# A change to a kernel

A Trainium2 kernel in Tile. Each change is traced through the code before it is run; then its result is given, and at the end why.

## The inputs

From the reference program:

~~~python
D_MODEL = 1024
BATCH = 1
SEQ = 1024
DEPTH = 1
CHUNK = 64
N_MIXERS = 2
HEAD_DIM = 64
N_HEADS = D_MODEL // HEAD_DIM
Q_BLOCK = 128
FOX_IN = 4 * D_MODEL + N_HEADS
D_FF = -(-8 * D_MODEL // (3 * 256)) * 256
DECAY_LORA = 64
AAA_LORA = 64
GATE_LORA = 128
N_FOX = (DEPTH + N_MIXERS - 1) // N_MIXERS
N_RWKV = DEPTH // N_MIXERS
DEEPNORM_ALPHA = (2 * DEPTH) ** 0.25
DEEPNORM_BETA = (8 * DEPTH) ** -0.25
LN_EPS = 1e-5
QK_EPS = 1e-6
GN_EPS = HEAD_DIM * 1e-5
FORGET_BIAS_INIT = 2.0
kernel_name = "fox_rwkv7_deepnorm_adaln_trunk"
_drawn_inputs = setup_inputs
def setup_inputs(seed: int = 0) -> dict:
    key = jax.random.key(seed)
    ks = iter(jax.random.split(key, 40))
    f32 = jnp.float32
    nrm = lambda shape, s: jax.random.normal(next(ks), shape, f32) * s
    D = D_MODEL
    fan = D ** -0.5
    fox_col_scale = jnp.ones((FOX_IN,), f32).at[2 * D:3 * D].set(DEEPNORM_BETA)
    rkv_scale = jnp.array([1.0, 1.0, DEEPNORM_BETA], f32).reshape(1, 3, 1, 1)
    return {
        "x": nrm((BATCH, SEQ, D), 1.0),
        "c": nrm((BATCH, D), 1.0),
        "ada_w": nrm((DEPTH, D, 6 * D), 0.5 * fan),
        "ada_b": nrm((DEPTH, 6 * D), 0.02),
        "ln_g": 1.0 + nrm((DEPTH, 2, D), 0.02),
        "ln_b": nrm((DEPTH, 2, D), 0.02),
        "ffn_w_in": nrm((DEPTH, D, 2 * D_FF), fan),
        "ffn_w_out": nrm((DEPTH, D_FF, D), D_FF ** -0.5 * DEEPNORM_BETA),
        "fox_w_in": nrm((N_FOX, D, FOX_IN), fan) * fox_col_scale,
        "fox_b_f": FORGET_BIAS_INIT + nrm((N_FOX, N_HEADS), 0.1),
        "fox_q_g": 1.0 + nrm((N_FOX, HEAD_DIM), 0.02),
        "fox_k_g": 1.0 + nrm((N_FOX, HEAD_DIM), 0.02),
        "fox_w_o": nrm((N_FOX, D, D), fan * DEEPNORM_BETA),
        "rwkv_mu": jax.random.uniform(next(ks), (N_RWKV, 6, D), f32, 0.0, 1.0),
        "rwkv_w_rkv": nrm((N_RWKV, 3, D, D), fan) * rkv_scale,
        "rwkv_w0": nrm((N_RWKV, D), 0.5),
        "rwkv_w1": nrm((N_RWKV, D, DECAY_LORA), fan),
        "rwkv_w2": nrm((N_RWKV, DECAY_LORA, D), 0.1 * DECAY_LORA ** -0.5),
        "rwkv_a0": nrm((N_RWKV, D), 0.1),
        "rwkv_a1": nrm((N_RWKV, D, AAA_LORA), fan),
        "rwkv_a2": nrm((N_RWKV, AAA_LORA, D), 0.1 * AAA_LORA ** -0.5),
        "rwkv_g1": nrm((N_RWKV, D, GATE_LORA), fan),
        "rwkv_g2": nrm((N_RWKV, GATE_LORA, D), GATE_LORA ** -0.5),
        "rwkv_k_k": 0.85 + nrm((N_RWKV, D), 0.05),
        "rwkv_k_a": 1.0 + nrm((N_RWKV, D), 0.05),
        "rwkv_r_k": nrm((N_RWKV, N_HEADS, HEAD_DIM), 0.1),
        "rwkv_lnx_g": 1.0 + nrm((N_RWKV, D), 0.02),
        "rwkv_lnx_b": nrm((N_RWKV, D), 0.02),
        "rwkv_w_o": nrm((N_RWKV, D, D), fan * DEEPNORM_BETA),
    }
def setup_inputs(seed=0):
    import zlib
    import numpy as np
    out = dict(_drawn_inputs(seed))
    spreads = {}
    factors = {'ada_b': 6.923, 'fox_b_f': 64.0, 'fox_q_g': 54.23, 'fox_k_g': 57.667}
    for name, (base, spread) in spreads.items():
        noise = np.random.default_rng([zlib.crc32(name.encode()), seed]).standard_normal(out[name].shape)
        drawn = base * np.exp(spread * noise) if base else spread * noise
        out[name] = __import__('jax').numpy.asarray(drawn.astype(out[name].dtype))
    for name, factor in factors.items():
        out[name] = (out[name] * factor).astype(out[name].dtype)
    return out
~~~

## The kernel

This version passes the check below.

~~~python
from contextlib import ExitStack
import concourse.bass as bass
import concourse.tile as tile
from concourse import mybir
from concourse.masks import make_identity
from concourse._compat import with_exitstack
F32 = mybir.dt.float32
F32R = mybir.dt.float32r
BF16 = mybir.dt.bfloat16
AF = mybir.ActivationFunctionType
ALU = mybir.AluOpType
AX = mybir.AxisListType
PSUM = bass.MemoryType.PSUM
P = 128
T = 1024
D = 1024
H = 16
HD = 64
DFF = 2816
KT = D // P
TT = T // P
NP = H // 2
ALPHA = 2.0 ** 0.25
LN_EPS = 1e-5
QK_EPS = 1e-6
NEG = -1.0e30
HALVES = (1, 0)
LAG = 2
GC = (1, 0, 3, 2, 1, 3, 2, 1, 2, 2, 5, 2)
def f32(ap):
    return ap.bitcast(F32)
def move(nc, dst, src):
    (nc.sync).dma_start(dst.bitcast(F32), src.bitcast(F32))
@with_exitstack
def fox_trunk_kernel(
    ctx: ExitStack,
    tc: tile.TileContext,
    x: bass.AP,
    c: bass.AP,
    ada_w: bass.AP,
    ada_b: bass.AP,
    ln_g: bass.AP,
    ln_b: bass.AP,
    ffn_w_in: bass.AP,
    ffn_w_out: bass.AP,
    fox_w_in: bass.AP,
    fox_b_f: bass.AP,
    fox_q_g: bass.AP,
    fox_k_g: bass.AP,
    fox_w_o: bass.AP,
    out: bass.AP,
):
    nc = tc.nc
    x2 = x[0]
    adaw = ada_w[0]
    win = fox_w_in[0]
    wo = fox_w_o[0]
    fwi = ffn_w_in[0]
    fwo = ffn_w_out[0]
    out2 = out[0]
    const = ctx.enter_context(tc.tile_pool(name="const", bufs=1))
    ident = const.tile([P, P], F32, name="ident")
    make_identity(nc, ident)
    identb = const.tile([P, P], BF16, name="identb")
    nc.vector.tensor_copy(identb, ident)
    maskb = const.tile([P, P], BF16, name="maskb")
    nc.gpsimd.memset(maskb, 0.0)
    nc.gpsimd.affine_select(
        out=maskb, in_=maskb, compare_op=ALU.is_ge, fill=NEG, base=0,
        pattern=[[-1, P]], channel_multiplier=1,
    )
    ones = const.tile([P, P], F32, name="ones")
    nc.vector.memset(ones, 1.0)
    nhalf = const.tile([P, 16], F32, name="nhalf")
    nc.vector.memset(nhalf, -0.5)
    psS = ctx.enter_context(tc.tile_pool(name="psS", bufs=1, space=PSUM, reuse_waits="tile"))
    ps_cm = tc.tile_pool(name="ps", bufs=1, space=PSUM, reuse_waits="tile")
    ps = ps_cm.__enter__()
    def bankS(name):
        return psS.tile([P, 2, 512], F32, name=name, tag="S", bufs=2)
    def bank(tag, name):
        return ps.tile([P, 512], F32, name=name, tag=tag, bufs=3 if tag == "T" else 1)
    dram = ctx.enter_context(tc.tile_pool(name="dram", bufs=1, space=bass.MemoryType.DRAM))
    nc.scalar.preload_act_table_set("natural_log_exp_and_others")
    pro_cm = tc.tile_pool(name="pro", bufs=1, side="right", reuse_waits="tile")
    pro = pro_cm.__enter__()
    rows_c = pro.tile([KT, P], F32, name="rows_c")
    nc.sync.dma_start(rows_c, c.rearrange("o (k p) -> (o k) p", p=P))
    rows_a = pro.tile([6 * KT, P], F32, name="rows_a")
    nc.sync.dma_start(rows_a, ada_b.rearrange("o (k p) -> (o k) p", p=P))
    tp = bank("T", "tp_c")
    nc.tensor.transpose(tp[:, 0:KT], rows_c, ident[:KT, :KT])
    craw = const.tile([P, KT], F32, name="craw")
    nc.vector.tensor_copy(craw, tp[:, 0:KT])
    cden = const.tile([P, KT], F32, name="cden")
    nc.scalar.activation(cden, craw, AF.Exp, scale=-1.0)
    nc.vector.tensor_scalar(cden, cden, 1.0, None, op0=ALU.add)
    nc.vector.reciprocal(cden, cden)
    ccol = const.tile([P, KT], F32, name="ccol")
    nc.vector.tensor_tensor(ccol, craw, cden, ALU.mult)
    tp = bank("T", "tp_ab")
    nc.tensor.transpose(tp[:, 0:48], rows_a, ident[:48, :48])
    bcol = const.tile([P, 48], F32, name="bcol")
    nc.vector.tensor_copy(bcol, tp[:, 0:48])
    sh1 = const.tile([P, KT], F32, name="sh1")
    sc1 = const.tile([P, KT], F32, name="sc1")
    gate1b = const.tile([P, D], F32, name="gate1b")
    gate2b = const.tile([P, D], F32, name="gate2b")
    colA = const.tile([P, KT], F32, name="colA")
    colB = const.tile([P, KT], F32, name="colB")
    hTp = ctx.enter_context(tc.tile_pool(name="hT", bufs=1, reuse_waits="tile"))
    hTh, hTl = [None, None], [None, None]
    for th in (1, 0):
        hTh[th] = hTp.tile([P, KT, 512], F32R, name=f"hTh{th}", tag=f"h{th}")
        hTl[th] = hTp.tile([P, KT, 512], F32R, name=f"hTl{th}", tag=f"l{th}")
    qs = [dram.tile([2, P, T], F32R, name=f"qs{p}") for p in range(NP)]
    ks = [dram.tile([2, P, T], F32R, name=f"ks{p}") for p in range(NP)]
    vs = [dram.tile([8, T, P], F32R, name=f"vs{i}") for i in range(2)]
    fq = dram.tile([H, 4, T], F32R, name="fq")
    fk = dram.tile([H, 4, T], F32R, name="fk")
    rs_d = [[dram.tile([8, P], F32, name=f"rsd{p}_{hf}") for hf in range(2)] for p in range(NP)]
    wt_cm = tc.tile_pool(name="wt", bufs=1, reuse_waits="tile")
    wt = wt_cm.__enter__()
    def split_w(src_ap, shape, raw_tag, tag, name, pool, raw_bufs, bufs, eng=None):
        raw = pool.tile(shape, F32, name=f"{name}r", tag=raw_tag, bufs=raw_bufs)
        nc.sync.dma_start(raw, src_ap)
        hi = pool.tile(shape, F32R, name=f"{name}h", tag=tag + "h", bufs=bufs)
        lo = pool.tile(shape, F32R, name=f"{name}l", tag=tag + "l", bufs=bufs)
        nc.scalar.copy(hi, raw)
        (eng or nc.vector).tensor_tensor(lo, raw, f32(hi), ALU.subtract)
        return hi, lo
    def load_chunk(col, name, pool_from=4):
        r = []
        for k2 in range(KT // 2):
            src = win[k2 * 256:(k2 + 1) * 256, col:col + 512].rearrange("(k p) e -> p k e", p=P)
            r.append(split_w(src, [P, 2, 512], "wr", "w", f"{name}_{k2}", wt, 3, 6,
                             nc.gpsimd if k2 >= pool_from else nc.vector))
        return r
    def mm3(acc, k, kn, lh, ll, rh, rl):
        nc.tensor.matmul(acc, lh, rh, start=(k == 0), stop=False)
        nc.tensor.matmul(acc, lh, rl, start=False, stop=False)
        nc.tensor.matmul(acc, ll, rh, start=False, stop=(k == kn - 1))
    def proj_mm(acc, tt, kt, w):
        th, o = divmod(tt, 4)
        wh, wl = w[kt // 2]
        mm3(acc, kt, KT, hTh[th][:, kt, o * P:(o + 1) * P], hTl[th][:, kt, o * P:(o + 1) * P],
            wh[:, kt % 2, :], wl[:, kt % 2, :])
    accS = [bankS("acc0_0"), bankS("acc0_1")]
    accs = [accS[0][:, 0, :], accS[0][:, 1, :], accS[1][:, 0, :], accS[1][:, 1, :]]
    accs += [bank("O", "acc0_4"), bank("T", "acc0_5")]
    w0, xks = [], {}
    def pro_ada(kt):
        aw = pro.tile([P, KT, 2, P], F32, name=f"aw{kt}", tag="aw", bufs=4)
        for n in range(2):
            nc.sync.dma_start(
                aw[:, :, n, :],
                adaw[:, n * D + kt * P:n * D + (kt + 1) * P].rearrange("(k p) m -> p k m", p=P),
            )
        xk = pro.tile([P, TT, P], F32, name=f"xk{kt}", tag="xk", bufs=4)
        nc.sync.dma_start(xk, x2[:, kt * P:(kt + 1) * P].rearrange("(t p) m -> p t m", p=P))
        xks[kt] = xk
        aa = pro.tile([P, 2, 2, P], F32, name=f"aa{kt}", tag="aa", bufs=2)
        for k in range(KT):
            a = aa[:, k % 2]
            if k < 2:
                nc.vector.tensor_scalar(a, aw[:, k], ccol[:, k:k + 1], None, op0=ALU.mult)
            else:
                nc.vector.scalar_tensor_tensor(a, aw[:, k], ccol[:, k:k + 1], a, op0=ALU.mult, op1=ALU.add)
        nc.vector.tensor_tensor(aa[:, 0], aa[:, 0], aa[:, 1], ALU.add)
        mp = bank("T", f"mp{kt}")
        for n in range(2):
            nc.tensor.matmul(mp[:, n:n + 1], aa[:, 0, n, :], ones[:, 0:1], start=True, stop=True)
        nc.vector.tensor_scalar(sh1[:, kt:kt + 1], mp[:, 0:1], bcol[:, kt:kt + 1], None, op0=ALU.add)
        nc.vector.tensor_scalar(sc1[:, kt:kt + 1], mp[:, 1:2], 1.0, bcol[:, 8 + kt:9 + kt],
                                op0=ALU.add, op1=ALU.add)
        if kt % 2 == 0:
            src = win[kt * P:(kt + 2) * P, 0:512].rearrange("(k p) e -> p k e", p=P)
            w0.append(split_w(src, [P, 2, 512], "wr", "w", f"q0_{kt // 2}", wt, 3, 6))
    pro_ada(0)
    pro_ada(1)
    for kt in range(KT):
        xk = xks[kt]
        if kt + 2 < KT:
            pro_ada(kt + 2)
        for th in range(2):
            xt = bank("T", f"xt{kt}_{th}")
            for i in range(4):
                nc.tensor.transpose(xt[:, i * P:(i + 1) * P], xk[:, th * 4 + i, :], ident)
            nc.scalar.activation(hTh[th][:, kt, :], xt, AF.Identity,
                                 scale=sc1[:, kt:kt + 1], bias=sh1[:, kt:kt + 1])
            h32 = pro.tile([P, 512], F32, name=f"h32_{kt}_{th}", tag="h32", bufs=3)
            nc.scalar.activation(h32, xt, AF.Identity,
                                 scale=sc1[:, kt:kt + 1], bias=sh1[:, kt:kt + 1])
            nc.gpsimd.tensor_tensor(hTl[th][:, kt, :], h32, f32(hTh[th][:, kt, :]), ALU.subtract)
        wh, wl = w0[kt // 2]
        for part in range(2):
            for tt, a in enumerate(accs):
                th, o = divmod(tt, 4)
                cs = slice(o * P, (o + 1) * P)
                if part == 0:
                    nc.tensor.matmul(a, hTh[th][:, kt, cs], wh[:, kt % 2, :], start=(kt == 0), stop=False)
                    nc.tensor.matmul(a, hTh[th][:, kt, cs], wl[:, kt % 2, :], start=False, stop=False)
                else:
                    nc.tensor.matmul(a, hTl[th][:, kt, cs], wh[:, kt % 2, :], start=False, stop=(kt == KT - 1))
    pro_cm.__exit__(None, None, None)
    ld0_cm = tc.tile_pool(name="ld0", bufs=1, side="right", reuse_waits="tile")
    ld = [ld0_cm.__enter__()]
    pv_cm = tc.tile_pool(name="pv", bufs=1, side="right", reuse_waits="tile")
    pv = pv_cm.__enter__()
    pw_cm = tc.tile_pool(name="pw", bufs=1, side="right", reuse_waits="tile")
    pw = pw_cm.__enter__()
    gcol = pw.tile([P, 2], F32, name="gcol")
    for i, g in enumerate((fox_q_g, fox_k_g)):
        for r in range(2):
            nc.sync.dma_start(gcol[r * HD:(r + 1) * HD, i:i + 1], g.rearrange("o d -> d o"))
    nc.vector.tensor_scalar(gcol[:, 0:1], gcol[:, 0:1], HD ** -0.5, None, op0=ALU.mult)
    bf = pw.tile([H, 1], F32, name="bf")
    nc.sync.dma_start(bf, fox_b_f.rearrange("o h -> h o"))
    xh = {}
    def qk_norm(acc, tt, nm):
        sq = pw.tile([P, 8, HD], F32, name=f"sq{nm}{tt}", tag="sq", bufs=2)
        a3 = acc.rearrange("p (h d) -> p h d", d=HD)
        nc.scalar.activation(sq, a3, AF.Square)
        ms = pw.tile([P, 8], F32, name=f"ms{nm}{tt}", tag="ms", bufs=2)
        nc.vector.tensor_reduce(ms, sq, axis=AX.X, op=ALU.add)
        nc.vector.tensor_scalar(ms, ms, 1.0 / HD, QK_EPS, op0=ALU.mult, op1=ALU.add)
        ri = pw.tile([P, 8], F32, name=f"ri{nm}{tt}", tag="ri", bufs=2)
        nc.gpsimd.tensor_tensor(ri, ms, nhalf[:, 0:8], ALU.pow)
        qn = pw.tile([P, 8, HD], F32, name=f"qn{nm}{tt}", tag="qn", bufs=7)
        nc.vector.tensor_tensor(qn, a3, ri.unsqueeze(2).to_broadcast([P, 8, HD]), ALU.mult)
        xh[nm, tt] = qn
    def qk_store(nm, ci, th):
        gi, dst = (0, qs) if nm[0] == "q" else (1, ks)
        g = gcol[:, gi:gi + 1]
        for p2 in range(2):
            st = bankS(f"st{nm}{th}{p2}")
            for i in range(4):
                qn = xh[nm, th * 4 + i].rearrange("p h d -> p (h d)")
                for k in range(2):
                    pr = p2 * 2 + k
                    nc.tensor.transpose(st[:, k, i * P:(i + 1) * P], qn[:, pr * P:(pr + 1) * P], ident)
            hi = pw.tile([P, 2, 512], F32R, name=f"qh{nm}{th}{p2}", tag="qth", bufs=1)
            lo = pw.tile([P, 2, 512], F32R, name=f"ql{nm}{th}{p2}", tag="qtl", bufs=1)
            nc.scalar.activation(hi, st, AF.Copy, scale=g)
            nc.vector.scalar_tensor_tensor(lo, st, g, f32(hi), op0=ALU.mult, op1=ALU.subtract)
            for k in range(2):
                d = dst[ci * 4 + p2 * 2 + k]
                for part, tl in ((0, hi), (1, lo)):
                    move(nc, d[part, :, th * 512:(th + 1) * 512], tl[:, k, :])
    def v_store(acc, tt, ci):
        vt = pv.tile([P, 4, 4, HD], F32R, name=f"vt{ci}{tt}", tag="vt", bufs=2)
        a4 = acc.rearrange("p (a b d) -> p a b d", b=2, d=HD)
        nc.scalar.copy(vt[:, :, 0::3, :], a4)
        nc.vector.tensor_tensor(vt[:, :, 1:3, :], a4, f32(vt[:, :, 0::3, :]), ALU.subtract)
        move(
            nc, vs[ci][:, tt * P:(tt + 1) * P, :].rearrange("h p e -> p h e"),
            vt.rearrange("p a b d -> p (a b d)").rearrange("p (h e) -> p h e", e=P),
        )
    def forget():
        wfr = pw.tile([P, KT, H], F32, name="wfr")
        nc.sync.dma_start(wfr, win[:, 3 * D:3 * D + H].rearrange("(k p) h -> p k h", p=P))
        wf = pw.tile([P, KT, 48], F32R, name="wf")
        nc.vector.memset(f32(wf), 0.0)
        nc.scalar.copy(wf[:, :, 0:H], wfr)
        nc.vector.tensor_tensor(wf[:, :, 32:48], wfr, f32(wf[:, :, 0:H]), ALU.subtract)
        onesr = pw.tile([H, 512], F32R, name="onesr")
        nc.vector.tensor_scalar(onesr, ones[:H, 0:1].to_broadcast([H, 512]), 1.0, None, op0=ALU.mult)
        prev = []
        def half(th):
            a = bank("T", f"fa{th}")
            for kt in range(KT):
                nc.tensor.matmul(a[:48, :], wf[:, kt, :], hTh[th][:, kt, :], start=(kt == 0), stop=False)
                nc.tensor.matmul(a[:48, :], wf[:, kt, :], hTl[th][:, kt, :], start=False, stop=(kt == KT - 1))
            def tl(nm, dt=F32):
                return pw.tile([H, 512], dt, name=f"{nm}{th}", tag=nm, bufs=1)
            t0 = tl("f0")
            nc.scalar.copy(t0, a[32:48, :])
            z = tl("f1")
            nc.vector.scalar_tensor_tensor(z, a[:H, :], bf[:, 0:1], t0, op0=ALU.add, op1=ALU.add)
            az = tl("f2")
            nc.vector.scalar_tensor_tensor(az, z, -1.0, z, op0=ALU.mult, op1=ALU.max)
            e = tl("f0")
            nc.scalar.activation(e, az, AF.Exp, scale=-1.0)
            w = tl("f2")
            nc.vector.tensor_scalar(w, e, 1.0, None, op0=ALU.add)
            lw = tl("f3")
            nc.scalar.activation(lw, w, AF.Ln)
            d = tl("f4")
            nc.vector.scalar_tensor_tensor(d, w, 1.0, e, op0=ALU.subtract, op1=ALU.subtract)
            nc.vector.reciprocal(w, w)
            nc.vector.tensor_tensor(d, d, w, ALU.mult)
            nc.vector.tensor_tensor(d, d, lw, ALU.subtract)
            lf = tl("f3")
            nc.vector.scalar_tensor_tensor(lf, z, 0.0, d, op0=ALU.min, op1=ALU.add)
            F = pw.tile([H, 512], F32, name=f"F{th}", tag=f"F{th}")
            nc.vector.tensor_tensor_scan(F, ones[:H, 0:1].to_broadcast([H, 512]), lf,
                                         prev[0][:, 511:512] if prev else 0.0, op0=ALU.mult, op1=ALU.add)
            prev.append(F)
            if th:
                warm = pw.tile([H, 1], F32, name="warm")
                nc.scalar.activation(warm, F[:, 511:512], AF.Tanh)
            Fh, Fl = tl("f0", F32R), tl("f2", F32R)
            nc.scalar.copy(Fh, F)
            nc.vector.tensor_tensor(Fl, F, f32(Fh), ALU.subtract)
            nh, nl = tl("f4", F32R), tl("f1", F32R)
            nc.vector.tensor_scalar(nh, f32(Fh), -1.0, None, op0=ALU.mult)
            nc.vector.tensor_scalar(nl, f32(Fl), -1.0, None, op0=ALU.mult)
            cs = slice(th * 512, (th + 1) * 512)
            for r in range(2):
                move(nc, fq[:, r, cs], onesr)
                move(nc, fk[:, 2 + r, cs], onesr)
            move(nc, fq[:, 2, cs], Fh)
            move(nc, fq[:, 3, cs], Fl)
            move(nc, fk[:, 0, cs], nh)
            move(nc, fk[:, 1, cs], nl)
        return half
    def out_bank(tt, name):
        return bank("O" if tt % 4 == 3 else "T", name)
    def chunk(kind, nm, ci, w, pre=(), side=None):
        for tt in range(TT):
            if tt < len(pre):
                acc = pre[tt]
            else:
                acc = out_bank(tt, f"{nm}acc{tt}")
                for kt in range(KT):
                    proj_mm(acc, tt, kt, w)
            if kind == "v":
                v_store(acc, tt, ci)
            else:
                qk_norm(acc, tt, nm)
            for f in later.pop(0, []):
                f()
            if side and tt in side:
                side[tt]()
            if kind == "qk" and tt % 4 == 3:
                later.setdefault(3 if tt < len(pre) else 2, []).append(lambda th=tt // 4: qk_store(nm, ci, th))
            for k in sorted(later):
                later.setdefault(k - 1, []).extend(later.pop(k))
    later = {}
    cols = {n: pw.tile([P, KT], F32, name=f"c{n}") for n in (3, 4)}
    def ada_piece(n, half):
        col = n * D + half * 512
        acc = pw.tile([P, 512], F32, name=f"ar{n}{half}", tag="ar", bufs=2)
        for k2 in range(KT // 2):
            raw = pw.tile([P, 2, 512], F32, name=f"aw2_{n}{half}{k2}", tag="aw2", bufs=2)
            nc.sync.dma_start(raw, adaw[k2 * 256:(k2 + 1) * 256, col:col + 512]
                              .rearrange("(k p) e -> p k e", p=P))
            for k in range(2):
                kk = k2 * 2 + k
                if kk == 0:
                    nc.vector.tensor_scalar(acc, raw[:, k], ccol[:, 0:1], None, op0=ALU.mult)
                else:
                    nc.vector.scalar_tensor_tensor(acc, raw[:, k], ccol[:, kk:kk + 1], acc,
                                                   op0=ALU.mult, op1=ALU.add)
        def finish():
            b = bank("T", f"arp{n}{half}")
            if n in (2, 5):
                dst = gate1b if n == 2 else gate2b
                abr = pw.tile([P, 512], F32, name=f"abr{n}{half}", tag="F1")
                nc.sync.dma_start(abr, ada_b[:, col:col + 512].to_broadcast([P, 512]))
                nc.tensor.matmul(b, ones, acc, start=True, stop=True)
                nc.vector.tensor_tensor(dst[:, half * 512:(half + 1) * 512], b, abr, ALU.add)
            else:
                for i in range(4):
                    nc.tensor.matmul(b[:, i:i + 1], acc[:, i * P:(i + 1) * P], ones[:, 0:1],
                                     start=True, stop=True)
                nc.vector.tensor_tensor(cols[n][:, half * 4:half * 4 + 4], b[:, 0:4],
                                        bcol[:, n * 8 + half * 4:n * 8 + half * 4 + 4], ALU.add)
        later.setdefault(3, []).append(finish)
    def ln1_cols():
        rows_l = pw.tile([2 * KT, P], F32, name="rows_l")
        nc.sync.dma_start(rows_l[0:8, :], ln_g[0, 0:1].rearrange("o (k p) -> (o k) p", p=P))
        nc.sync.dma_start(rows_l[8:16, :], ln_b[0, 0:1].rearrange("o (k p) -> (o k) p", p=P))
        b = bank("T", "lnp")
        nc.tensor.transpose(b[:, 0:16], rows_l, ident[:16, :16])
        nc.vector.tensor_scalar(cols[4], cols[4], 1.0, None, op0=ALU.add)
        nc.vector.tensor_tensor(colA, b[:, 0:8], cols[4], ALU.mult)
        nc.vector.tensor_tensor(colB, b[:, 8:16], cols[4], ALU.mult)
        nc.vector.tensor_tensor(colB, colB, cols[3], ALU.add)
    def piece(n, half):
        return lambda: ada_piece(n, half)
    def load(h):
        pr, s = divmod(h, 2)
        pool = ld[s]
        qa = pool.tile([P, T], F32R, name=f"qa{h}", tag="qa")
        ka = pool.tile([P, T], F32R, name=f"ka{h}", tag="ka")
        qb = pool.tile([68, T], F32R, name=f"qb{h}", tag="qb")
        kb = pool.tile([68, T], F32R, name=f"kb{h}", tag="kb")
        va = pool.tile([P, TT, P], F32R, name=f"va{h}", tag="va")
        rows = slice(s * HD, (s + 1) * HD)
        for r in range(2):
            move(nc, qa[r * HD:(r + 1) * HD, :], qs[pr][r, rows, :])
            move(nc, ka[r * HD:(r + 1) * HD, :], ks[pr][0, rows, :])
        move(nc, qb[0:HD, :], qs[pr][0, rows, :])
        move(nc, qb[HD:68, :], fq[h])
        move(nc, kb[0:HD, :], ks[pr][1, rows, :])
        move(nc, kb[HD:68, :], fk[h])
        move(nc, va, vs[h // 8][h % 8].rearrange("(k p) e -> p k e", p=P))
        return qa, qb, ka, kb, va
    gws = {}
    def gate_raw(pr):
        raw = ld[0].tile([P, KT, P], F32, name=f"wor{pr}", tag="owr", bufs=1)
        nc.sync.dma_start(raw, win[:, 3 * D + H + pr * P:3 * D + H + (pr + 1) * P]
                          .rearrange("(k p) e -> p k e", p=P))
        gws[pr] = [raw]
    wk0 = load_chunk(D, "k0", 1)
    chunk("qk", "q0", 0, w0, accs)
    wv0 = load_chunk(2 * D, "v0")
    chunk("qk", "k0", 0, wk0)
    wq1 = load_chunk(512, "q1")
    fh = forget()
    chunk("v", "v0", 0, wv0, side={1: piece(2, 0), 3: lambda: fh(0), 4: piece(2, 1), 6: lambda: fh(1)})
    wk1 = load_chunk(D + 512, "k1")
    chunk("qk", "q1", 1, wq1, side={1: piece(3, 0), 5: piece(3, 1)})
    wv1 = load_chunk(2 * D + 512, "v1")
    chunk("qk", "k1", 1, wk1, side={1: piece(4, 0), 5: piece(4, 1)})
    first = load(0)
    gate_raw(0)
    chunk("v", "v1", 1, wv1, side={0: piece(5, 0), 2: piece(5, 1), 5: ln1_cols})
    for k in sorted(later):
        for f in later.pop(k):
            f()
    pw_cm.__exit__(None, None, None)
    pv_cm.__exit__(None, None, None)
    wt_cm.__exit__(None, None, None)
    y_cm = tc.tile_pool(name="yp", bufs=1, side="right", reuse_waits="tile")
    yp = y_cm.__enter__()
    y32 = yp.tile([P, NP, T], F32, name="y32")
    at_cms = []
    def right(name):
        cm = tc.tile_pool(name=name, bufs=1, side="right", reuse_waits="tile")
        at_cms.append(cm)
        return cm.__enter__()
    a_o, ld1, a_p, a_t, at = [right(f"at_{n}") for n in "olptx"]
    ld.append(ld1)
    def scores(h, tl, lcs, probs):
        qa, qb, ka, kb, _ = tl
        s = h % 2
        def product(j, o, c0, w):
            q = slice(j * P, (j + 1) * P)
            nc.tensor.matmul(o, qa[:, q], ka[:, c0:c0 + w], start=True, stop=False)
            nc.tensor.matmul(o, qb[:, q], kb[:, c0:c0 + w], start=False, stop=True)
        def softmax(j, view, diag, pv, axis):
            hf, jj = divmod(j, 4)
            nc.vector.tensor_tensor(diag, diag, maskb, ALU.add)
            nm = at.tile([P, 1], F32, name=f"nm{h}_{j}", tag="nm", bufs=8)
            nc.vector.tensor_reduce(nm, view, axis=axis, op=ALU.max, negate=True)
            nc.scalar.activation(pv, view, AF.Exp, bias=nm, accum_out=lcs[hf][:, s * 4 + jj:s * 4 + jj + 1])
        for j in (4, 5, 6, 7):
            w = (j + 1) * P // 2
            st = bankS(f"s{h}_{j}")
            pt = a_p.tile([P, 2 * w], F32, name=f"p{h}_{j}", tag=f"p{j}", bufs=2)
            probs[j] = pt
            product(j, st[:, 0, 0:w], 0, w)
            yield
            product(j, st[:, 1, 0:w], w, w)
            softmax(j, st[:, :, 0:w], st[:, 1, w - P:w], pt.rearrange("p (a b) -> p a b", a=2), AX.XY)
            yield
        for j in (0, 2):
            st = bankS(f"s{h}_{j}")
            pt = a_p.tile([P, (2 * j + 3) * P], F32, name=f"p{h}_{j}", tag=f"p{j}", bufs=2)
            for i in range(2):
                probs[j + i] = pt[:, i * (j + 1) * P:]
                product(j + i, st[:, i, 0:(j + i + 1) * P], 0, (j + i + 1) * P)
                if i == 0:
                    yield
            for i in range(2):
                L = (j + i + 1) * P
                softmax(j + i, st[:, i, 0:L], st[:, i, L - P:L], probs[j + i][:, 0:L], AX.X)
            yield
    def values(h, tl, probs):
        va = tl[4]
        s = h % 2
        os_ = {}
        def product(hf, kbk, c0, ph, pl):
            nkb = 4 * (hf + 1)
            if kbk == 0:
                os_[hf] = bank("O", f"o{h}_{hf}")
            o = os_[hf]
            nc.tensor.matmul(o[:, c0:], va[:, kbk, :], ph[:, c0:], start=(kbk == 0), stop=False)
            nc.tensor.matmul(o[:, c0:], va[:, kbk, :], pl[:, c0:], start=False, stop=(kbk == nkb - 1))
            if kbk == nkb - 1:
                mine = slice(s * HD, (s + 1) * HD)
                other = slice((1 - s) * HD, (2 - s) * HD)
                tmp = at.tile([P, 512], F32, name=f"yt{h}_{hf}", tag="yt", bufs=1)
                nc.scalar.copy(tmp[mine, :], o[other, :])
                nc.vector.tensor_tensor(y32[mine, h // 2, hf * 512:(hf + 1) * 512], o[mine, :], tmp[mine, :],
                                        ALU.add)
                if s:
                    gate(h // 2, hf)
        for hf in HALVES:
            for kbk in range(4 * (hf + 1)):
                j0 = max(kbk - 4 * hf, 0)
                tb = bank("T", f"t{h}_{hf}_{kbk}")
                for jj in range(j0, 4):
                    nc.tensor.transpose(tb[:, jj * P:(jj + 1) * P],
                                        probs[hf * 4 + jj][:, kbk * P:(kbk + 1) * P], ident)
                c0 = j0 * P
                ph = a_t.tile([P, 512], F32R, name=f"ph{h}_{hf}_{kbk}", tag="ph", bufs=4)
                pl = a_t.tile([P, 512], F32R, name=f"pl{h}_{hf}_{kbk}", tag="pl", bufs=4)
                nc.scalar.copy(ph[:, c0:], tb[:, c0:])
                nc.vector.tensor_tensor(pl[:, c0:], tb[:, c0:], f32(ph[:, c0:]), ALU.subtract)
                while wait and len(wait) >= LAG + (wait[0][1][1] == 0):
                    f, a = wait.pop(0)
                    f(*a)
                wait.append((product, (hf, kbk, c0, ph, pl)))
                yield
    def gate_weights(pr, part):
        raw = gws[pr][0][:, part * 4:part * 4 + 4, :]
        wh = a_o.tile([P, 4, P], F32R, name=f"woh{pr}{part}", tag=f"owh{part}", bufs=1)
        wl = a_o.tile([P, 4, P], F32R, name=f"wol{pr}{part}", tag=f"owl{part}", bufs=1)
        nc.scalar.copy(wh, raw)
        nc.vector.tensor_tensor(wl, raw, f32(wh), ALU.subtract)
        gws[pr].append((wh, wl))
    def gates():
        gate_weights(0, 0)
        for pr in range(NP):
            gate_weights(pr, 1)
            for hf in HALVES:
                a = bank("T", f"og{pr}_{hf}")
                for kt in range(KT):
                    if hf == HB and kt == 5 and pr + 1 < NP:
                        gate_raw(pr + 1)
                        gate_weights(pr + 1, 0)
                    wh, wl = gws[pr][1 + kt // 4]
                    for n, (l, r) in enumerate(((wh, hTh), (wl, hTh), (wh, hTl))):
                        nc.tensor.matmul(a, l[:, kt % 4, :], r[hf][:, kt, :], start=(kt == 0 and n == 0),
                                         stop=(kt == KT - 1 and n == 2))
                        if kt == KT - 1 and n == 2:
                            sg = at.tile([P, 512], F32, name=f"sg{pr}_{hf}", tag="sg", bufs=2)
                            nc.scalar.activation(sg, a, AF.Tanh, scale=0.5)
                            nc.gpsimd.tensor_scalar(sg, sg, 0.5, 0.5, op0=ALU.mult, op1=ALU.add)
                            sgs[pr, hf] = sg
                        yield
    def inverse_sums(pr, hf, lc):
        rc = at.tile([P, 8], F32, name=f"rc{pr}_{hf}", tag="rc", bufs=2)
        nc.vector.reciprocal(rc, lc)
        tb = bank("T", f"rt{pr}_{hf}")
        nc.tensor.transpose(tb[:8, 0:P], rc, ident)
        rr = at.tile([8, P], F32, name=f"rr{pr}_{hf}", tag="rr", bufs=2)
        nc.vector.tensor_copy(rr, tb[:8, 0:P])
        nc.sync.dma_start(rs_d[pr][hf], rr)
        lb = at.tile([P, 512], F32, name=f"lb{pr}_{hf}", tag="lb", bufs=2)
        rsrc = rs_d[pr][hf].rearrange("(s j) p -> s (j p)", s=2)
        for s in range(2):
            nc.sync.dma_start(lb[s * HD:(s + 1) * HD, :], rsrc[s:s + 1, :].to_broadcast([HD, 512]))
        return lb
    def gate(pr, hf):
        lbs = state[pr][1]
        nc.gpsimd.tensor_tensor(lbs[hf], lbs[hf], sgs[pr, hf], ALU.mult)
        y = y32[:, pr, hf * 512:(hf + 1) * 512]
        nc.gpsimd.tensor_tensor(y, y, lbs[hf], ALU.mult)
    h2h, h2l = [None, None], [None, None]
    HA, HB = HALVES
    def open_h2(hf, pool, tags):
        h2h[hf] = pool.tile([P, KT, 512], F32R, name=f"h2h{hf}", tag=tags[0])
        h2l[hf] = pool.tile([P, KT, 512], F32R, name=f"h2l{hf}", tag=tags[1])
    def wo_weights(hf, cc, raws):
        cs = slice(cc * 256, (cc + 1) * 256)
        w = []
        for k4 in range(2):
            nm = f"wo{hf}{cc}{k4}"
            pool, tag, n = raws[k4]
            raw = pool.tile([P, 4, 256], F32, name=f"{nm}r", tag=tag, bufs=n)
            nc.sync.dma_start(raw, wo[k4 * 512:(k4 + 1) * 512, cs].rearrange("(k p) e -> p k e", p=P))
            if cc % 2 == 0:
                wh, wl = [ld[0].tile([P, 4, 256], F32R, name=nm + n, tag=("qa", "ka", "qb", "kb")[k4 * 2 + i])
                          for i, n in enumerate("hl")]
            else:
                wh, wl = [wow.tile([P, 4, 256], F32R, name=nm + n, tag="w" + n, bufs=2) for n in "hl"]
            nc.scalar.copy(wh, raw)
            nc.vector.tensor_tensor(wl, raw, f32(wh), ALU.subtract)
            w.append((wh, wl))
        return w
    def split_y(hf, pr, yh, yl, eng):
        y = y32[:, pr, hf * 512:(hf + 1) * 512]
        nc.scalar.copy(yh[:, pr, :], y)
        eng.tensor_tensor(yl[:, pr, :], y, f32(yh[:, pr, :]), ALU.subtract)
    def run(g, n=1):
        for _ in range(n):
            next(g, None)
    state = {}
    def start(h):
        pr = h // 2
        if h % 2 == 0:
            state[pr] = {hf: at.tile([P, 8], F32, name=f"lc{pr}_{hf}", tag="lc", bufs=4) for hf in HALVES}, {}
        tl, probs = (load(h) if h else first), {}
        return tl, probs, scores(h, tl, state[pr][0], probs)
    sgs, gg = {}, gates()
    cur, wait = start(0), []
    run(cur[2], 12)
    for h in range(H):
        pr = h // 2
        nxt = start(h + 1) if h + 1 < H else None
        v = values(h, cur[0], cur[1])
        for step in range(12):
            if h % 2 and step in (2, 4):
                hf = HALVES[step // 2 - 1]
                state[pr][1][hf] = inverse_sums(pr, hf, state[pr][0][hf])
            if h == H - 1:
                if step == 1:
                    open_h2(HB, hTp, (f"h{HA}", f"l{HA}"))
                    yh, yl = h2h[HB], h2l[HB]
                if 2 <= step < 2 + NP - 1:
                    split_y(HA, step - 2, yh, yl, nc.gpsimd)
                if step == 6:
                    wo_first = wo_weights(HA, 0, ((ld[0], "owr", 1), (ld[0], "va", 1)))
            run(gg, GC[step])
            run(v)
            if nxt:
                run(nxt[2])
        cur = nxt
    for f, a in wait:
        f(*a)
    for cm in reversed(at_cms):
        cm.__exit__(None, None, None)
    accs2 = {}
    for hf, tag in ((HA, "h"), (HB, "l")):
        accs2[hf] = hTp.tile([P, 4, D], F32, name=f"acc{hf}", tag=f"{tag}{HB}")
    open_h2(HA, ctx.enter_context(tc.tile_pool(name="h2p", bufs=1, reuse_waits="tile")), ("h", "l"))
    def row(tt):
        return accs2[tt // 4][:, tt % 4, :]
    def ln_stats(pool, st, name):
        mv = pool.tile([P, 2], F32, name=f"mv{name}", tag="mv", bufs=2)
        nc.vector.bn_aggr(mv, st)
        ve = pool.tile([P, 1], F32, name=f"ve{name}", tag="ve", bufs=2)
        nc.vector.tensor_scalar(ve, mv[:, 1:2], LN_EPS, None, op0=ALU.add)
        rstd = pool.tile([P, 1], F32, name=f"rstd{name}", tag="rstd", bufs=2)
        nc.gpsimd.tensor_tensor(rstd, ve, nhalf[:, 0:1], ALU.pow)
        return mv, rstd
    def norm1(sts, hf, pool):
        for i in range(4):
            tt = hf * 4 + i
            mv, rstd = ln_stats(pool, sts[i], f"a{tt}")
            nc.vector.tensor_scalar(row(tt), row(tt), mv[:, 0:1], rstd[:, 0:1],
                                    op0=ALU.subtract, op1=ALU.mult)
    def ffn_in(hf, pool, tag, n, k2s):
        for k2 in k2s:
            sp = bankS(f"h2t{hf}{k2}")
            for k in range(2):
                for i in range(4):
                    kt = k2 * 2 + k
                    nc.tensor.transpose(sp[:, k, i * P:(i + 1) * P],
                                        row(hf * 4 + i)[:, kt * P:(kt + 1) * P], ident)
            for k in range(2):
                kt = k2 * 2 + k
                b = sp[:, k, :]
                nc.scalar.activation(h2h[hf][:, kt, :], b, AF.Identity,
                                     scale=colA[:, kt:kt + 1], bias=colB[:, kt:kt + 1])
                h32 = pool.tile([P, 512], F32, name=f"h32b{hf}{kt}", tag=tag, bufs=n)
                nc.scalar.activation(h32, b, AF.Identity,
                                     scale=colA[:, kt:kt + 1], bias=colB[:, kt:kt + 1])
                nc.vector.tensor_tensor(h2l[hf][:, kt, :], h32, f32(h2h[hf][:, kt, :]), ALU.subtract)
    wor_cm, wow_cm, wop_cm = [tc.tile_pool(name=n, bufs=1, side="right", reuse_waits="tile")
                              for n in ("wor", "wow", "wop")]
    wor, wow, wop = wor_cm.__enter__(), wow_cm.__enter__(), wop_cm.__enter__()
    yh0 = wop.tile([P, KT, 512], F32R, name="yh")
    yl0 = wop.tile([P, KT, 512], F32R, name="yl")
    stats = {}
    for hf in HALVES:
        sts = stats[hf] = [None] * 4
        for i in range(4):
            tt = hf * 4 + i
            nc.sync.dma_start(row(tt), x2[tt * P:(tt + 1) * P, :])
        if hf == HA:
            split_y(HA, NP - 1, yh, yl, nc.vector)
        else:
            yh, yl = yh0, yl0
        for cc in range(4):
            cs = slice(cc * 256, (cc + 1) * 256)
            w = wo_first if hf == HA and cc == 0 else wo_weights(hf, cc, ((wor, "wr", 2),) * 2)
            if hf == HA and cc:
                for pr in range((cc - 1) * 3, min(cc * 3, NP)):
                    split_y(HB, pr, yh0, yl0, nc.vector)
            for i in range(4):
                tt = hf * 4 + i
                a = out_bank(i, f"wa{tt}_{cc}")[:, 0:256]
                for kt in range(KT):
                    wh, wl = w[kt // 4]
                    mm3(a, kt, KT, yh[:, kt, i * P:(i + 1) * P], yl[:, kt, i * P:(i + 1) * P],
                        wh[:, kt % 4, :], wl[:, kt % 4, :])
                tmp = wop.tile([P, 256], F32, name=f"zt{tt}_{cc}", tag="zt", bufs=2)
                nc.vector.tensor_tensor(tmp, a, gate1b[:, cs], ALU.mult)
                nc.vector.scalar_tensor_tensor(row(tt)[:, cs], row(tt)[:, cs], ALPHA, tmp,
                                               op0=ALU.mult, op1=ALU.add)
                if cc == 0:
                    sts[i] = wop.tile([P, 4, 6], F32, name=f"st{tt}", tag="st", bufs=5)
                nc.vector.bn_stats(sts[i][:, cc, :], row(tt)[:, cs])
            if hf == HB and cc == 0:
                ffn_in(HA, wop, "h32", 1, range(4))
        norm1(sts, hf, wop)
    for cm in (wop_cm, wow_cm, wor_cm, y_cm, ld0_cm, ps_cm):
        cm.__exit__(None, None, None)
    ps2 = ctx.enter_context(tc.tile_pool(name="ps2", bufs=1, space=PSUM, reuse_waits="tile"))
    fpa = ctx.enter_context(tc.tile_pool(name="fpa", bufs=1, side="right", reuse_waits="tile"))
    fpb = ctx.enter_context(tc.tile_pool(name="fpb", bufs=1, side="right", reuse_waits="tile"))
    fp = ctx.enter_context(tc.tile_pool(name="fp", bufs=1, side="right", reuse_waits="tile"))
    NF = DFF // P
    def load_win(ff):
        w = []
        for n in range(2):
            col = n * DFF + ff * P
            raw = fpa.tile([P, KT, P], F32, name=f"wi{ff}{n}r", tag="wir", bufs=2)
            nc.sync.dma_start(raw, fwi[:, col:col + P].rearrange("(k p) e -> p k e", p=P))
            hi = (fpb if ff % 2 else fpa).tile([P, KT, P], F32R, name=f"wi{ff}{n}h", tag="wih", bufs=2)
            lo = (fpb if ff % 2 else fpa).tile([P, KT, P], F32R, name=f"wi{ff}{n}l", tag="wil", bufs=2)
            nc.scalar.copy(hi, raw)
            nc.vector.tensor_tensor(lo, raw, f32(hi), ALU.subtract)
            w.append((hi, lo))
        return w
    def hidden(ff, hf, w, uh, ul, mid=None):
        g = ps2.tile([P, 512], F32, name=f"g{ff}{hf}", tag="g", bufs=2)
        u = ps2.tile([P, 512], F32, name=f"u{ff}{hf}", tag="u", bufs=2)
        for a, (wh, wl) in ((g, w[0]), (u, w[1])):
            if mid and a is u:
                mid()
            for kt in range(KT):
                mm3(a, kt, KT, wh[:, kt, :], wl[:, kt, :], h2h[hf][:, kt, :], h2l[hf][:, kt, :])
        sl = fpa.tile([P, 512], F32, name=f"sl{ff}{hf}", tag="sl", bufs=2)
        nc.scalar.activation(sl, g, AF.Silu)
        u32 = fpa.tile([P, 512], F32, name=f"u32{ff}{hf}", tag="u32", bufs=2)
        nc.vector.tensor_tensor(u32, sl, u, ALU.mult)
        nc.scalar.copy(uh, u32)
        nc.vector.tensor_tensor(ul, u32, f32(uh), ALU.subtract)
    def load_wout(ff):
        raw = fp.tile([P, D], F32, name=f"wq{ff}r", tag="wqr", bufs=1)
        nc.sync.dma_start(raw, fwo[ff * P:(ff + 1) * P, :])
        nc.vector.tensor_tensor(raw, raw, gate2b, ALU.mult)
        hi, lo = [fp.tile([P, D], F32R, name=f"wq{ff}{n}", tag="wq" + n, bufs=4)
                  for n in "hl"]
        nc.scalar.copy(hi, raw)
        nc.vector.tensor_tensor(lo, raw, f32(hi), ALU.subtract)
        return hi, lo
    groups = [2] * 9 + [4]
    g0 = 0
    for G in groups:
        last = g0 + G == NF
        us = [[None, None] for _ in range(G)]
        for i0 in range(0, G, 2):
            ws = [load_win(g0 + i0 + i) for i in range(2)]
            for hf in HALVES:
                for i in range(2):
                    ff = g0 + i0 + i
                    uh, ul = [fp.tile([P, 512], F32R, name=f"u{n}{ff}{hf}", tag="u" + n, bufs=8) for n in "hl"]
                    hidden(ff, hf, ws[i], uh, ul, None if ff != 1 or hf == HB else
                           lambda: ffn_in(HB, fpa, "u32", 2, range(2, 4)))
                    if ff == 0 and hf == HA:
                        ffn_in(HB, fpa, "u32", 2, range(2))
                    us[i0 + i][hf] = (uh, ul)
        if g0 == 0:
            for n, src in enumerate((ln_g, ln_b)):
                gb = fp.tile([P, D], F32, name=f"gb{n}", tag="wq" + "hl"[n], bufs=4)
                nc.sync.dma_start(gb, src[0, 0:1].to_broadcast([P, D]))
                nc.scalar.mul(gb, gb, ALPHA)
                for tt in range(TT):
                    eng = nc.vector
                    eng.tensor_tensor(row(tt), row(tt), gb, ALU.mult if n == 0 else ALU.add)
        wq = [load_wout(g0 + i) for i in range(G)]
        if last:
            lnr = []
            for n, src in enumerate((ln_g, ln_b)):
                t = fpa.tile([P, D], F32, name=f"ln2_{n}", tag="wir", bufs=2)
                nc.sync.dma_start(t, src[0, 1:2].to_broadcast([P, D]))
                lnr.append(t)
        tiles = [hf * 4 + o for hf in HALVES for o in range(4)]
        for tt in tiles:
            hf, o = divmod(tt, 4)
            end = last and tt == tiles[-1]
            cuts = [(0, 512), (512, 768), (768, 896), (896, 1024)] if end else [(0, 512), (512, 1024)]
            st = fp.tile([P, 4, 6], F32, name=f"st2_{tt}", tag="st2", bufs=2) if last else None
            a = row(tt)
            if last and o % 2:
                ys = [ps2.tile([P, 512], F32, name=f"y{g0}_{tt}{cc}", tag="gu"[cc % 2], bufs=2)[:, 0:c1 - c0]
                      for cc, (c0, c1) in enumerate(cuts)]
            else:
                y = bankS(f"y{g0}_{tt}").rearrange("p a b -> p (a b)")
                ys = [y[:, c0:c1] for c0, c1 in cuts]
            for cc, (c0, c1) in enumerate(cuts):
                cs = slice(c0, c1)
                for i in range(G):
                    uh, ul = us[i][hf]
                    wh, wl = wq[i]
                    mm3(ys[cc], i, G, uh[:, o * P:(o + 1) * P], ul[:, o * P:(o + 1) * P], wh[:, cs], wl[:, cs])
                todo = range(len(cuts)) if cc else ()
                for k in () if not last else (cc,) if o % 2 else todo:
                    ks = slice(*cuts[k])
                    nc.vector.tensor_tensor(a[:, ks], ys[k], a[:, ks], ALU.add)
                    nc.vector.bn_stats(st[:, k, :], a[:, ks])
            if not last:
                nc.vector.tensor_tensor(a, y, a, ALU.add)
                continue
            mv, rstd = ln_stats(fp, st[:, 0:len(cuts), :], f"b{tt}")
            rows = slice(tt * P, (tt + 1) * P)
            parts = ((0, 640), (640, D)) if end else ((0, D),)
            for n in range(2):
                for c0, c1 in parts:
                    b = a[:, c0:c1]
                    nc.vector.scalar_tensor_tensor(b, b, (mv, rstd)[n][:, 0:1], lnr[n][:, c0:c1],
                                                   op0=(ALU.subtract, ALU.mult)[n], op1=(ALU.mult, ALU.add)[n])
                    if n:
                        nc.sync.dma_start(out2[rows, c0:c1], b)
        g0 += G
_INS = ["x", "c", "ada_w", "ada_b", "ln_g", "ln_b", "ffn_w_in", "ffn_w_out", "fox_w_in", "fox_b_f",
        "fox_q_g", "fox_k_g", "fox_w_o"]
_OUTS = [((1, 1024, 1024), "float32")]
_BACC = {"dynamic_dma_scratch_size": 1024}
def kernel(**inputs):
    import numpy as _np
    import concourse.bacc as _bacc
    import concourse.tile as _tile
    from concourse import mybir as _mybir
    from concourse.bass_utils import run_bass_kernel_spmd as _run
    nc = _bacc.Bacc("TRN2", target_bir_lowering=False, num_devices=1, **_BACC)
    arrays, args = {}, []
    for name in _INS:
        a = _np.ascontiguousarray(inputs[name])
        arrays[f"in_{name}_dram"] = a
        args.append(nc.dram_tensor(f"in_{name}_dram", a.shape, _mybir.dt.from_np(a.dtype), kind="ExternalInput").ap())
    for i, (shape, dtype) in enumerate(_OUTS):
        dt = _mybir.dt.from_np(_np.dtype(dtype))
        args.append(nc.dram_tensor(f"out_{i}_dram", shape, dt, kind="ExternalOutput").ap())
    with _tile.TileContext(nc) as tc:
        fox_trunk_kernel(tc, *args)
    r = _run(nc, [arrays], core_ids=[0])
    got = tuple(r.results[0][f"out_{i}_dram"] for i in range(len(_OUTS)))
    return got[0]
~~~

## The check

Each version is built for the chip and then run in the instruction-level simulator with its race detector on. The run must end, and the outputs must be finite and agree with the reference within bounds. A version can fail by a data race, a semaphore race, a deadlock, NaN or inf, wrong values, a read of memory that it has not written, or a refusal by the build. The simulator fills memory that was never written with NaN and refuses most reads of bytes that still belong to an earlier tile. Tile gives a tile its slot at its first write; tiles of one tag take their slots in the order in which the code first writes them, while other ready work may be reordered; a deadlock over slots is found when the kernel is built.

## Change 1, to the kernel above

~~~diff
--- before.py
+++ after.py
@@ -147,51 +147,72 @@
             wh[:, kt % 2, :], wl[:, kt % 2, :])
     accS = [bankS("acc0_0"), bankS("acc0_1")]
     accs = [accS[0][:, 0, :], accS[0][:, 1, :], accS[1][:, 0, :], accS[1][:, 1, :]]
-    accs += [bank("O", "acc0_4"), bank("T", "acc0_5")]
-    w0, xks = [], {}
-    def pro_ada(kt):
-        aw = pro.tile([P, KT, 2, P], F32, name=f"aw{kt}", tag="aw", bufs=4)
+    accs.append(bank("T", "acc0_4"))
+    w0, aws, xks, aas, xts = [], {}, {}, {}, {}
+    def pro_load(kt):
+        aws[kt] = pro.tile([P, KT, 2, P], F32, name=f"aw{kt}", tag="aw", bufs=4)
         for n in range(2):
             nc.sync.dma_start(
-                aw[:, :, n, :],
+                aws[kt][:, :, n, :],
                 adaw[:, n * D + kt * P:n * D + (kt + 1) * P].rearrange("(k p) m -> p k m", p=P),
             )
-        xk = pro.tile([P, TT, P], F32, name=f"xk{kt}", tag="xk", bufs=4)
-        nc.sync.dma_start(xk, x2[:, kt * P:(kt + 1) * P].rearrange("(t p) m -> p t m", p=P))
-        xks[kt] = xk
-        aa = pro.tile([P, 2, 2, P], F32, name=f"aa{kt}", tag="aa", bufs=2)
+        xks[kt] = pro.tile([P, TT, P], F32, name=f"xk{kt}", tag="xk", bufs=4)
+        nc.sync.dma_start(xks[kt], x2[:, kt * P:(kt + 1) * P].rearrange("(t p) m -> p t m", p=P))
+    def pro_w(k2):
+        src = win[k2 * 256:(k2 + 1) * 256, 0:512].rearrange("(k p) e -> p k e", p=P)
+        w0.append(split_w(src, [P, 2, 512], "wr", "w", f"q0_{k2}", wt, 3, 6))
+    def pro_sum(kt):
+        aa = aas[kt] = pro.tile([P, 2, 2, P], F32, name=f"aa{kt}", tag="aa", bufs=4)
         for k in range(KT):
             a = aa[:, k % 2]
             if k < 2:
-                nc.vector.tensor_scalar(a, aw[:, k], ccol[:, k:k + 1], None, op0=ALU.mult)
+                nc.vector.tensor_scalar(a, aws[kt][:, k], ccol[:, k:k + 1], None, op0=ALU.mult)
             else:
-                nc.vector.scalar_tensor_tensor(a, aw[:, k], ccol[:, k:k + 1], a, op0=ALU.mult, op1=ALU.add)
-        nc.vector.tensor_tensor(aa[:, 0], aa[:, 0], aa[:, 1], ALU.add)
-        mp = bank("T", f"mp{kt}")
+                nc.vector.scalar_tensor_tensor(a, aws[kt][:, k], ccol[:, k:k + 1], a, op0=ALU.mult, op1=ALU.add)
+        if kt:
+            nc.vector.tensor_tensor(aa[:, 0], aa[:, 0], aa[:, 1], ALU.add)
+    def pro_cols(kt):
+        mp = bank("O", f"mp{kt}")
         for n in range(2):
-            nc.tensor.matmul(mp[:, n:n + 1], aa[:, 0, n, :], ones[:, 0:1], start=True, stop=True)
+            m = 1 if kt else 2
+            for i in range(m):
+                nc.tensor.matmul(mp[:, n:n + 1], aas[kt][:, i, n, :], ones[:, 0:1],
+                                 start=(i == 0), stop=(i == m - 1))
         nc.vector.tensor_scalar(sh1[:, kt:kt + 1], mp[:, 0:1], bcol[:, kt:kt + 1], None, op0=ALU.add)
         nc.vector.tensor_scalar(sc1[:, kt:kt + 1], mp[:, 1:2], 1.0, bcol[:, 8 + kt:9 + kt],
                                 op0=ALU.add, op1=ALU.add)
-        if kt % 2 == 0:
-            src = win[kt * P:(kt + 2) * P, 0:512].rearrange("(k p) e -> p k e", p=P)
-            w0.append(split_w(src, [P, 2, 512], "wr", "w", f"q0_{kt // 2}", wt, 3, 6))
-    pro_ada(0)
-    pro_ada(1)
-    for kt in range(KT):
-        xk = xks[kt]
-        if kt + 2 < KT:
-            pro_ada(kt + 2)
+    def pro_xt(kt):
         for th in range(2):
-            xt = bank("T", f"xt{kt}_{th}")
+            xt = xts[kt, th] = bank("T", f"xt{kt}_{th}")
             for i in range(4):
-                nc.tensor.transpose(xt[:, i * P:(i + 1) * P], xk[:, th * 4 + i, :], ident)
+                nc.tensor.transpose(xt[:, i * P:(i + 1) * P], xks[kt][:, th * 4 + i, :], ident)
+    def pro_h(kt):
+        for th in range(2):
+            xt = xts[kt, th]
             nc.scalar.activation(hTh[th][:, kt, :], xt, AF.Identity,
                                  scale=sc1[:, kt:kt + 1], bias=sh1[:, kt:kt + 1])
             h32 = pro.tile([P, 512], F32, name=f"h32_{kt}_{th}", tag="h32", bufs=3)
             nc.scalar.activation(h32, xt, AF.Identity,
                                  scale=sc1[:, kt:kt + 1], bias=sh1[:, kt:kt + 1])
-            nc.gpsimd.tensor_tensor(hTl[th][:, kt, :], h32, f32(hTh[th][:, kt, :]), ALU.subtract)
+            eng = nc.gpsimd if kt or th else nc.vector
+            eng.tensor_tensor(hTl[th][:, kt, :], h32, f32(hTh[th][:, kt, :]), ALU.subtract)
+    pro_load(0)
+    pro_sum(0)
+    pro_xt(0)
+    pro_cols(0)
+    pro_h(0)
+    pro_w(0)
+    pro_load(1)
+    for kt in range(KT):
+        if kt + 2 < KT:
+            pro_load(kt + 2)
+            if kt % 2 == 0:
+                pro_w(kt // 2 + 1)
+        if kt + 1 < KT:
+            pro_sum(kt + 1)
+            pro_xt(kt + 1)
+            pro_cols(kt + 1)
+            pro_h(kt + 1)
         wh, wl = w0[kt // 2]
         for part in range(2):
             for tt, a in enumerate(accs):
@@ -333,7 +354,7 @@
             if side and tt in side:
                 side[tt]()
             if kind == "qk" and tt % 4 == 3:
-                later.setdefault(3 if tt < len(pre) else 2, []).append(lambda th=tt // 4: qk_store(nm, ci, th))
+                later.setdefault(4 if tt < len(pre) else 3, []).append(lambda th=tt // 4: qk_store(nm, ci, th))
             for k in sorted(later):
                 later.setdefault(k - 1, []).extend(later.pop(k))
     later = {}
~~~

### Trace

1. The diff, in order:
   - `accs` drops from six entries to five; the fifth moves to tag T and `acc0_5` disappears.
   - `pro_ada` and the transposes and `hTh`/`hTl` work of the loop body are split into `pro_load`, `pro_w`, `pro_sum`, `pro_cols`, `pro_xt` and `pro_h`, passing tiles through `aws`, `xks`, `aas` and `xts`.
   - `aa` goes from 2 to 4 bufs. For kt=0 its two halves are added on the tensor engine.
   - `mp` moves from tag T to tag O.
   - `hTl[0][:, 0, :]` is computed on the vector engine.
   - The prologue runs one kt ahead.
   - `qk_store` delays change from 3/2 to 4/3.

2. PSUM total. S holds 2 tiles of 2 banks, T holds 3 and O holds 1, which is 8 banks. No buffer count in PSUM changes, so the total still fits exactly.

3. Do the T slots lock? First writes run `tp_c`, `tp_ab`, `xt0_0`, `xt0_1`, `xt1_0`, `xt1_1`, `acc0_4`, `xt2_0`, and so on. `xt0_1` takes the slot of `tp_c`, already copied to `craw`. `xt1_0` takes the slot of `tp_ab`, and `xt1_1` takes the slot of `xt0_0`, which `pro_h(0)` has read. `acc0_4` takes the slot of `xt0_1`, also read by `pro_h(0)`. At kt=1, `pro_xt(2)` needs two slots, and `pro_h(1)` freed both during trip kt=0. At kt=6, `pro_xt(7)` follows `pro_h(6)`. One accumulator plus one xt pair is three slots at every trip.

4. Tag O with one slot. Each `mp` is written in `pro_cols(kt)` and read at once by the `sh1` and `sc1` instructions, neither of which needs a later tile. After `mp7` the next O tile is `q0acc7`, since `out_bank(7)` gives O. The old `acc0_4` no longer sits in O, so nothing else holds the slot.

5. The kt=0 sum. `aas[0][:, i, n, :]` is [128,128] and `ones[:, 0:1]` is [128,1]. For n=0 there are two matmuls, start on i=0 and stop on i=1; then n=1 starts. Does the second start spoil column 0? The Trainium skill's PSUM page says the first matmul of a group clears the written bits of the whole bank, on the quadrants that the matmul writes, but not its data. Column 0 is finished by then and receives no further addition. Both halves of `aa` were written in full by k=0 to 7. The arithmetic is the same sum.

6. Weights. `pro_w(0)` runs before the loop, and the condition then gives k2=1, 2, 3 at kt=0, 2, 4. `w0[kt // 2]` first reads index 1 at kt=2 and index 3 at kt=6, each appended earlier. Chunk q0 now computes tt=5 through `proj_mm(acc, 5, kt, w0)`, which reads the four pairs still live.

7. Who writes the moved reads? `pro_sum(kt)` reads `aws[kt]`. Load 0 and load 1 precede the loop, and load kt+2 comes a full trip before its sum. `pro_h` reads `sh1` and `sc1`, which `pro_cols` of the same kt writes just before. The main matmuls at kt read `hTh` and `hTl` from `pro_h(kt)`, run one trip earlier or before the loop. The vector subtract of SBUF operands is legal.

8. SBUF during the prologue, per partition: const about 10,208; hT 65,536; wt 12,288 + 24,576 + 24,576 = 61,440; pro 1,024 for the rows, 32,768 for aw, 16,384 for xk, 8,192 for aa and 6,144 for h32, which is 64,512. The total is about 201,700 bytes. The Trainium skill's SBUF page gives 224 KiB active and about 208 KiB after a full 16 KiB scratch; 208 KiB is 212,992, so roughly 11 KiB remains.

9. The delay in `chunk`. For q0, `len(pre)` is 5, so at tt=3 the store goes in at key 4. Decrements give 3 after tt=3, 2 after tt=4, 1 after tt=5 and 0 after tt=6. The pop comes in tt=7, after `qk_norm(acc, 7, nm)`. Tag `qn` has `bufs=7`, and by then qn0 to qn7 are eight tiles. The write of qn7 therefore comes, in code order, before the transposes that last read qn0. Before the change the pop came at tt=6 with exactly seven.

10. Is that a cycle? qn7's multiply must wait for qn0's release. The release needs the transposes of qn0 in both p2 passes. They write two S tiles, in the slots of `acc0_0` and `acc0_1`, whose readers are the norms of tt=0 to 3. They read qn0 to qn3 and `ident`. None of them needs qn7, `q0acc7`, or any output of the vector work behind qn7. Both st tiles get a slot without the first being drained. The transposes are ready work that the scheduler may place ahead of the blocked multiply.

11. Does the code already rest on a release that is written later? `start(h + 1)` writes `va{h+1}` into the single slot of `va{h-1}`. At that moment the `wait` list still holds products reading `va{h-1}`, and these are only emitted during `values(h)`. `load_chunk(D, "k0", 1)` likewise needs more than the two spare w slots before q0's last projections are written. The mechanism is exercised, and step 10 shows no edge running back. The cost is a stall of one norm.

12. The other delays. q0's th=1 enters at key 3 at tt=7 and is popped at k0 tt=2, with q4 to q7 and k0 to k2 live: seven. k0's th=0 enters at tt=3 and is popped at tt=6: seven. The same pattern holds for q1 and k1. k0's th=1 is stored in v0 at tt=2, before `first = load(0)`. k1's th=1 is stored in v1 at tt=2, ahead of the first load for h=8. `gcol` and `pw` outlive both.

13. The `later` keys for ada pieces. `piece(4, 1)` at k1 tt=5 finishes at v1 tt=0, before `ln1_cols` at tt=5. Its own key stays 3, so nothing moves there.

14. Weighing. The riskiest access is the eighth `qn` write into seven slots at tt=7. The line that closes it is `st = bankS(f"st{nm}{th}{p2}")` in `qk_store`: its two tiles find free S slots and depend only on qn0 to qn3. No stale read, wrong index or overflow appears elsewhere. The forecast is a pass, with a slot deadlock at build as the remaining doubt.

Verdict before the run: it passes the check (chance of passing: 84 in 100).

### Result

The version passed the check.

## Why change 1 passed

A near version deadlocked:

~~~text
DeadlockException: Deadlock detected!
Tile mp2_297 (needed by I-298, InstMatmult from kernel.py::179) is waiting for a slot of tag 'T' of pool 'ps' (bufs=3); all of that tag's slots are held by acc0_5_159, xt2_0_287, xt2_1_292.
Tile q0acc7_799 (needed by I-800, InstMatmult from kernel.py::140) is waiting for a slot of tag 'O' of pool 'ps' (bufs=1); all of that tag's slots are held by acc0_4_158.
Tile aa6_513 (needed by I-514, InstTensorScalarPtr from kernel.py::169) is waiting for a slot of tag 'aa' of pool 'pro' (bufs=4); all of that tag's slots are held by aa2_277, aa3_339, aa4_395, aa5_457.
[cut]
~~~

From that version to this one:

~~~diff
--- before.py
+++ after.py
@@ -148,5 +148,5 @@
     accS = [bankS("acc0_0"), bankS("acc0_1")]
     accs = [accS[0][:, 0, :], accS[0][:, 1, :], accS[1][:, 0, :], accS[1][:, 1, :]]
-    accs += [bank("O", "acc0_4"), bank("T", "acc0_5")]
+    accs.append(bank("T", "acc0_4"))
     w0, aws, xks, aas, xts = [], {}, {}, {}, {}
     def pro_load(kt):
@@ -173,5 +173,5 @@
             nc.vector.tensor_tensor(aa[:, 0], aa[:, 0], aa[:, 1], ALU.add)
     def pro_cols(kt):
-        mp = bank("T", f"mp{kt}")
+        mp = bank("O", f"mp{kt}")
         for n in range(2):
             m = 1 if kt else 2
@@ -355,5 +355,5 @@
                 side[tt]()
             if kind == "qk" and tt % 4 == 3:
-                later.setdefault(3 if tt < len(pre) else 2, []).append(lambda th=tt // 4: qk_store(nm, ci, th))
+                later.setdefault(4 if tt < len(pre) else 3, []).append(lambda th=tt // 4: qk_store(nm, ci, th))
             for k in sorted(later):
                 later.setdefault(k - 1, []).extend(later.pop(k))
~~~

The tightest place is tag T of pool `ps`, with three slots. From trip kt=1 one slot belongs to an accumulator until `qk_norm` in chunk q0, and `pro_xt(2)` fills the other two. Those two are released by the activations in `pro_h(2)`, which read `sc1` and `sh1`. These come from mp2, written after the transposes in code order. `mp = bank("O", f"mp{kt}")` keeps that column sum out of T, and `accs.append(bank("T", "acc0_4"))` leaves O's single slot free.

The near version had mp in T and acc0_4 in O. Its message shows the closed ring: mp2 waits while T is held by acc0_5, xt2_0 and xt2_1. The waits of q0acc7 on acc0_4 and of aa6 on aa2 to aa5 are likely consequences, since neither accumulator nor `aa` drains while mp2 is blocked. At mp1 the accumulator had not been written, so three slots sufficed. The original kernel wrote each mp before the xt tiles that needed it.

The deciding rule is first-write order within a tag, from the task's statement; the holders come from the message. No run isolates the changed store delay.

On a chip. No chip run of this version is shown, and a pass in the simulator leaves that open.

The trace in hindsight. The forecast was right. Step 4 decided it together with step 3: one accumulator and one xt pair fill T, while each mp has O to itself. Step 7 notes that `pro_h` reads columns from `pro_cols`, but no step joins these into the ring xt, `sc1`, mp that the near version met. Step 14 ranked the eighth `qn` write first instead. Recounted, steps 9 and 10 hold: the store is popped at tt=7 with eight `qn` tiles over seven slots, and its transposes need only qn0 to qn3 and two S slots. The SBUF sum is 201,696 bytes, leaving about 11,100 below about 212,800. The result settles the build-deadlock doubt, including the one over `qn`.

To carry over. When a prologue is reordered so that tiles of a tag are written before a small tile whose result releases them, count that tag's slots with every long-lived accumulator included. If the small tile shares the tag, check the first trip on which the accumulator is already live.
